# Per-row static schedule over one SBUF ring, a shared product buffer and eight hand-assigned PSUM banks, in place of the grouped tile-pool loop

A Trainium2 kernel in Tile, reviewed for correctness before it was run.

## The reference

~~~python
import numpy as np
def setup_inputs():
    batch, seq, dim = 32, 512, 1024
    return {
        "x": np.abs(np.random.randn(batch, seq, dim)).astype(np.float32) + 1e-6,
    }
def reference(x: np.ndarray) -> np.ndarray:
    return np.sum(1.0 / x, axis=-1).astype(np.float32)
import numpy as _np_drawn
_drawn = setup_inputs
def setup_inputs():
    _np_drawn.random.seed(35531676)
    return _drawn()
~~~

## The kernel before

This version passed the check below.

~~~python
from contextlib import ExitStack
import concourse.bass as bass
import concourse.tile as tile
from concourse import bass_utils, mybir
from concourse._compat import with_exitstack
from concourse.hw_specs import get_activation_tables
from concourse.masks import make_identity
@with_exitstack
def kernel_body(
    ctx: ExitStack,
    tc: tile.TileContext,
    x: bass.AP,
    out: bass.AP,
):
    nc = tc.nc
    f32 = mybir.dt.float32
    P = 128
    D = 1024
    H = D // 2
    F = 128
    S = float(2**17)
    GP, DV = nc.gpsimd, nc.vector
    A, B, C = (2, 0, GP, False), (2, 0, GP, True), (1, 1, GP, False)
    GROUPS = (
        [A, B, A, B, C, B, A, B] * 7
        + [A, B, A, B, A]
        + [(1, 0, GP, True), (1, 0, GP, False)] * 2
        + [(1, 0, GP, True), (1, 0, DV, True)]
    )
    Ln = mybir.ActivationFunctionType.Ln
    Exp = mybir.ActivationFunctionType.Exp
    mult = mybir.AluOpType.mult
    add = mybir.AluOpType.add
    x_v = x.flatten_outer_dims().rearrange("(p f) d -> p f d", p=P)
    out_v = out.flatten().rearrange("(p f) -> p f", p=P)
    act_sets = list(get_activation_tables(nc.m.arch).keys())
    nc.scalar.add_instruction(
        mybir.InstLoadActFuncSet(
            name=nc.get_next_instruction_name(),
            act_func_set_id=act_sets.index("natural_log_exp_and_others"),
            ins=[],
            outs=[],
        )
    )
    xpool = ctx.enter_context(tc.tile_pool(name="xpool", bufs=16))
    ppool = ctx.enter_context(tc.tile_pool(name="ppool", bufs=4))
    opool = ctx.enter_context(tc.tile_pool(name="opool", bufs=1))
    rpool = ctx.enter_context(
        tc.tile_pool(name="rpool", bufs=2, space=bass.MemoryType.PSUM)
    )
    spool = ctx.enter_context(
        tc.tile_pool(name="spool", bufs=2, space=bass.MemoryType.PSUM)
    )
    sums = opool.tile([P, F], f32)
    ident = opool.tile([P, P], f32)
    make_identity(nc, ident)
    c0 = 0
    for np_, ns, eng, on_pe in GROUPS:
        n = np_ + ns
        xt = xpool.tile([P, n, D], f32, tag="xt")
        nc.sync.dma_start(out=xt, in_=x_v[:, c0 : c0 + n, :])
        pr = ppool.tile([P, np_, H], f32, tag="pr")
        eng.tensor_tensor(out=pr, in0=xt[:, :np_, :H], in1=xt[:, :np_, H:], op=mult)
        if on_pe:
            sm = spool.tile([P, np_, H], f32, tag="sm")
            for j in range(np_):
                for h in range(2):
                    nc.tensor.matmul(
                        sm[:, j, :],
                        lhsT=ident,
                        rhs=xt[:, j, h * H : (h + 1) * H],
                        start=h == 0,
                        stop=h == 1,
                    )
        for j in range(np_, n):
            nc.scalar.activation(out=xt[:, j, :], in_=xt[:, j, :], func=Ln)
            nc.scalar.activation(
                out=xt[:, j, :],
                in_=xt[:, j, :],
                func=Exp,
                scale=-1.0,
                accum_out=sums[:, c0 + j : c0 + j + 1],
            )
        nc.scalar.activation(out=pr, in_=pr, func=Ln, scale=S)
        if on_pe:
            rc = pr
        else:
            rc = rpool.tile([P, np_, H], f32, tag="rc")
        nc.scalar.activation(out=rc, in_=pr, func=Exp, scale=-1.0)
        for j in range(np_):
            if on_pe:
                row, rec = rc[:, j, :], sm[:, j, :]
            else:
                row = xt[:, j, :].rearrange("p (h e) -> p h e", h=2)
                rec = rc[:, j, :].unsqueeze(1).to_broadcast([P, 2, H])
            nc.vector.tensor_tensor_reduce(
                out=row,
                in0=row,
                in1=rec,
                scale=S,
                scalar=0.0,
                op0=mult,
                op1=add,
                accum_out=sums[:, c0 + j : c0 + j + 1],
            )
        c0 += n
    assert c0 == F, c0
    nc.sync.dma_start(out=out_v, in_=sums)
_INS = ['x']
_OUTS = [((32, 512), 'float32')]
def kernel(**inputs):
    import numpy as _np
    import concourse.bacc as _bacc
    import concourse.tile as _tile
    from concourse import mybir as _mybir
    from concourse.bass_utils import run_bass_kernel_spmd as _run
    nc = _bacc.Bacc("TRN2", target_bir_lowering=False, num_devices=1)
    arrays, args = {}, []
    for name in _INS:
        a = _np.ascontiguousarray(inputs[name])
        if a.dtype.kind in "iu":
            a = a.astype(_np.int64)
        arrays[f"in_{name}_dram"] = a
        args.append(nc.dram_tensor(f"in_{name}_dram", a.shape, _mybir.dt.from_np(a.dtype), kind="ExternalInput").ap())
    for i, (shape, dtype) in enumerate(_OUTS):
        dt = _mybir.dt.from_np(_np.dtype(dtype))
        args.append(nc.dram_tensor(f"out_{i}_dram", shape, dt, kind="ExternalOutput").ap())
    with _tile.TileContext(nc) as tc:
        kernel_body(tc, *args)
    r = _run(nc, [arrays], core_ids=[0])
    got = tuple(r.results[0][f"out_{i}_dram"] for i in range(len(_OUTS)))
    return got[0]
~~~

## The change

The rewrite replaces rotating tile pools and a group table with a written plan of small operations, emitted in that order under `tc.manual_schedule()`. Input rows pass through a 40-row ring, half-row products through 22 slots of `prod`, and copies, half sums or reciprocals through eight PSUM banks named in the plan. Each row's sum of reciprocals is (x0+x1)/(x0·x1), with the division done as Exp(-Ln). The aim is to balance GpSimd, VectorE, ScalarE, TensorE and DMA row by row and to reuse each buffer as soon as its last reader has finished.

~~~diff
--- before.py
+++ after.py
@@ -17,17 +17,44 @@
     P = 128
     D = 1024
     H = D // 2
     F = 128
+    R = 40
+    NP = 22
     S = float(2**17)
-    GP, DV = nc.gpsimd, nc.vector
-    A, B, C = (2, 0, GP, False), (2, 0, GP, True), (1, 1, GP, False)
-    GROUPS = (
-        [A, B, A, B, C, B, A, B] * 7
-        + [A, B, A, B, A]
-        + [(1, 0, GP, True), (1, 0, GP, False)] * 2
-        + [(1, 0, GP, True), (1, 0, DV, True)]
-    )
+    PLAN = """
+        D8 D8 D8 D8 D8 P0+2 C3@7 S2@0 V3 L0+2 P2 S3@1 E0+2@6 P4+2 S6@2 L2+2 R0 E2+2 R1 S7@3
+        P6+2 L4+2 R2 R3 E4+2@6 L6+2 R4 P8+2 C11@5 E6+2 R5 D8 S10@0 V11 R6 L8+2 P10 S11@1 R7
+        E8+2@6 P12+2 S14@2 L10+2 R8 E10+2 R9 S15@3 P14+2 L12+2 R10 R11 E12+2@6 L14+2 R12
+        P16+2 C19@5 E14+2 R13 D8 S18@0 V19 R14 L16+2 P18 S19@1 R15 E16+2@6 P20+2 S22@2 L18+2
+        R16 E18+2 R17 S23@3 P22+2 L20+2 R18 R19 E20+2@6 L22+2 R20 D5 P24+2 C27@5 E22+2 R21
+        S26@0 V27 R22 L24+2 P26 S27@1 R23 E24+2@6 P28+2 S30@2 L26+2 R24 E26+2 R25 D6 S31@3
+        P30+2 L28+2 R26 R27 E28+2@6 L30+2 R28 E30+2 R29 P32+2 C35@5 S34@0 V35 R30 R31 L32+2
+        P34 S35@1 E32+2@6 P36+2 S38@2 L34+2 R32 D6 E34+2 R33 S39@3 P38+2 L36+2 R34 R35
+        E36+2@6 L38+2 R36 P42 C44@5 E38+2 R37 D7 C43@6 P47 V44 C46@7 V43 C41@5 R38 L47 P45
+        V46 E47 S42@0 V41 L46 P40 R39 L42+4 S43@1 E46 S44@2 E42+4 S45@3 L40+2 R42 R43 P55
+        E40+2 C53@7 R44 R45 P50 C49@6 V53 S47@0 V49 L53 P51 E53 W48 S41@1 P54 R47 L48+2
+        S40@0 D5 E48+2@6 R41 P52 L54+2 R49 P60 S57@1 L50+3 R40 W56 S56@0 P57 R48 E54+2@4 L60
+        R55 P59 S46@2 D4 L56+2 R54 P58 E50+3@5 S53@3 R46 P65 L58+2 R52 C61@4 E56+2 W62 S63@2
+        P63+2 R51 E60@7 V61 S64@6 R57 L61+2 R56 P66 L63+3 R60 S65@0 R53 L66 R50 D4 D3 S66@1
+        E61+2@3 P67 E66 R61 E63+3 S68@5 P72 R66 R62 P69 L72 S70@1 E72@7 R65 E58+2@3 P70 R63
+        S69@0 R64 W68 W71 L67+2 S67@2 R58 D3 L69+3 R59 D3 D2 D3 D2 S71@3 D3 P74 E67+2 R72
+        E69+3 P79 C75@6 R67 R68 C78@7 L79 P77 V75 S73@2 L74 V78 E79 W73 D2 L78 P76 R70 S74@4
+        E74 R71 E78@7 R69 L75+3 R78 S79@1 P80 R74 L73 C81@7 P82 E75+3@4 R79 C84@3 V81 P83
+        L80 R75 D2 S80@0 E73 V84 E80 S83@1 R76 D1 L81+4 P87 R80 P88 S85@3 R77 D2 D1 D1 E81+4
+        W85 S84@0 P86 R73 L85 R83 E85 S82@1 P89+2 L86+2 R85 R84 E86+2@6 C92@5 R82 L88+3 P91
+        R86 S81@0 D1 D1 D1 D1 D1 D1 V92 P93 E88+3@2 C95@6 R87 D1 S93@1 L91+3 W94 V95 R90
+        S91@5 L94+2 P96 R81 E91+3 R88 S92@0 P97+2 L96 R91 E94+2@6 R93 R92 E96@5 C99@4 P101
+        R94 L97+2 S101@0 V99 P100 E97+2@1 R95 S103@4 L99 P102 R97 L100+2 P103 S100@6 R96
+        L102 E100+2 R98 L103 P105 C104@7 R89 E102@5 S105@1 E103 P106 V104 E99@2 R102 L104+2
+        S106@3 P108 R99 L106 E104+2 P107 S108@5 R103 E106 R105 L107 R106 S107@1 E107 W111
+        W109 L111 W110 E111@7 S109@2 R107 L108+3 P112+2 R111 S104@1 E108+3 R101 R100 S110@0
+        P114+2 L112+2 R109 R104 E112+2@6 R108 S115@1 R110 L114+2 P116 R112 S114@0 E114+2
+        W118 W117 L116 R115 P119 S118@2 L117+2 R114 E116@6 R113 P120 E117+2 S117@0 R116 P121
+        L119+2 R118 S121@1 E119+2@6 W122 R117 L121+2 P123 S122@2 R119 E121+2 W124 R120
+        L123+2 P125 S125@0 R122 E123+2@5 R121 P126 L125 R124 S126@2 E125 P127 R123 L126
+        S127@1 E126 R125 L127 R126 E127 R127
+    """.split()
     Ln = mybir.ActivationFunctionType.Ln
     Exp = mybir.ActivationFunctionType.Exp
     mult = mybir.AluOpType.mult
     add = mybir.AluOpType.add
@@ -41,72 +68,119 @@
             ins=[],
             outs=[],
         )
     )
-    xpool = ctx.enter_context(tc.tile_pool(name="xpool", bufs=16))
-    ppool = ctx.enter_context(tc.tile_pool(name="ppool", bufs=4))
-    opool = ctx.enter_context(tc.tile_pool(name="opool", bufs=1))
-    rpool = ctx.enter_context(
-        tc.tile_pool(name="rpool", bufs=2, space=bass.MemoryType.PSUM)
+    pool = ctx.enter_context(tc.tile_pool(name="pool", bufs=1))
+    pspool = ctx.enter_context(
+        tc.tile_pool(name="pspool", bufs=1, space=bass.MemoryType.PSUM)
     )
-    spool = ctx.enter_context(
-        tc.tile_pool(name="spool", bufs=2, space=bass.MemoryType.PSUM)
-    )
-    sums = opool.tile([P, F], f32)
-    ident = opool.tile([P, P], f32)
+    ring = pool.tile([P, R, D], f32)
+    prod = pool.tile([P, NP, H], f32)
+    sums = pool.tile([P, F], f32)
+    ident = pool.tile([P, P], f32)
+    ps = pspool.tile([P, 8, H], f32)
     make_identity(nc, ident)
-    c0 = 0
-    for np_, ns, eng, on_pe in GROUPS:
-        n = np_ + ns
-        xt = xpool.tile([P, n, D], f32, tag="xt")
-        nc.sync.dma_start(out=xt, in_=x_v[:, c0 : c0 + n, :])
-        pr = ppool.tile([P, np_, H], f32, tag="pr")
-        eng.tensor_tensor(out=pr, in0=xt[:, :np_, :H], in1=xt[:, :np_, H:], op=mult)
-        if on_pe:
-            sm = spool.tile([P, np_, H], f32, tag="sm")
-            for j in range(np_):
+    def parse(tok):
+        body, _, b = tok[1:].partition("@")
+        r, _, n = body.partition("+")
+        return tok[0], int(r), int(n or 1), int(b) if b else None
+    ops = [parse(tok) for tok in PLAN]
+    pslot = {}
+    nextp = 0
+    for op, r, n, b in sorted(o for o in ops if o[0] == "L"):
+        if nextp + n > NP:
+            nextp = 0
+        for j in range(n):
+            pslot[r + j] = nextp + j
+        nextp = (nextp + n) % NP
+    def xs(r, h):
+        return ring[:, r % R, h * H : (h + 1) * H]
+    loaded = 0
+    bank, copied, halves = {}, {}, set()
+    with tc.manual_schedule():
+        for op, r, n, b in ops:
+            p = pslot.get(r)
+            if op == "D":
+                n, r = r, loaded
+                while n:
+                    a = r % R
+                    m = min(n, R - a)
+                    nc.sync.dma_start(
+                        out=ring[:, a : a + m, :], in_=x_v[:, r : r + m, :]
+                    )
+                    r, n = r + m, n - m
+                loaded = r
+            elif op == "P":
+                while n:
+                    a, p = r % R, pslot[r]
+                    m = min(n, R - a)
+                    nc.gpsimd.tensor_tensor(
+                        out=prod[:, p : p + m, :],
+                        in0=ring[:, a : a + m, :H],
+                        in1=ring[:, a : a + m, H:],
+                        op=mult,
+                    )
+                    r, n = r + m, n - m
+            elif op == "C":
+                copied[r] = b
+                nc.tensor.matmul(
+                    ps[:, b, :], lhsT=ident, rhs=xs(r, 1), start=True, stop=True
+                )
+            elif op in "WV":
+                in1 = xs(r, 1) if op == "W" else ps[:, copied[r], :]
+                nc.vector.tensor_tensor(
+                    out=prod[:, p, :], in0=xs(r, 0), in1=in1, op=mult
+                )
+            elif op == "S":
+                bank[r] = b
+                halves.add(r)
                 for h in range(2):
                     nc.tensor.matmul(
-                        sm[:, j, :],
+                        ps[:, b, :],
                         lhsT=ident,
-                        rhs=xt[:, j, h * H : (h + 1) * H],
+                        rhs=xs(r, h),
                         start=h == 0,
                         stop=h == 1,
                     )
-        for j in range(np_, n):
-            nc.scalar.activation(out=xt[:, j, :], in_=xt[:, j, :], func=Ln)
-            nc.scalar.activation(
-                out=xt[:, j, :],
-                in_=xt[:, j, :],
-                func=Exp,
-                scale=-1.0,
-                accum_out=sums[:, c0 + j : c0 + j + 1],
-            )
-        nc.scalar.activation(out=pr, in_=pr, func=Ln, scale=S)
-        if on_pe:
-            rc = pr
-        else:
-            rc = rpool.tile([P, np_, H], f32, tag="rc")
-        nc.scalar.activation(out=rc, in_=pr, func=Exp, scale=-1.0)
-        for j in range(np_):
-            if on_pe:
-                row, rec = rc[:, j, :], sm[:, j, :]
-            else:
-                row = xt[:, j, :].rearrange("p (h e) -> p h e", h=2)
-                rec = rc[:, j, :].unsqueeze(1).to_broadcast([P, 2, H])
-            nc.vector.tensor_tensor_reduce(
-                out=row,
-                in0=row,
-                in1=rec,
-                scale=S,
-                scalar=0.0,
-                op0=mult,
-                op1=add,
-                accum_out=sums[:, c0 + j : c0 + j + 1],
-            )
-        c0 += n
-    assert c0 == F, c0
-    nc.sync.dma_start(out=out_v, in_=sums)
+            elif op == "L":
+                pg = prod[:, p : p + n, :]
+                nc.scalar.activation(out=pg, in_=pg, func=Ln, scale=S)
+            elif op == "E":
+                pg = prod[:, p : p + n, :]
+                rc = pg
+                if b is not None:
+                    rc = ps[:, b : b + n, :]
+                    for j in range(n):
+                        bank[r + j] = b + j
+                nc.scalar.activation(out=rc, in_=pg, func=Exp, scale=-1.0)
+            elif op == "R":
+                other = ps[:, bank[r], :]
+                if r in halves:
+                    row = prod[:, p, :]
+                else:
+                    row = ring[:, r % R, :].rearrange("p (h e) -> p h e", h=2)
+                    other = other.unsqueeze(1).to_broadcast([P, 2, H])
+                nc.vector.tensor_tensor_reduce(
+                    out=row,
+                    in0=row,
+                    in1=other,
+                    scale=S,
+                    scalar=0.0,
+                    op0=mult,
+                    op1=add,
+                    accum_out=sums[:, r : r + 1],
+                )
+            elif op == "X":
+                row = ring[:, r % R, :]
+                nc.scalar.activation(out=row, in_=row, func=Ln)
+                nc.scalar.activation(
+                    out=row,
+                    in_=row,
+                    func=Exp,
+                    scale=-1.0,
+                    accum_out=sums[:, r : r + 1],
+                )
+        nc.sync.dma_start(out=out_v, in_=sums)
 _INS = ['x']
 _OUTS = [((32, 512), 'float32')]
 def kernel(**inputs):
     import numpy as _np
~~~

## The check

The check is the build for the chip, then a run in the instruction-level simulator with its race detector on. The run must end, and the outputs must be finite and agree with the reference within bounds. The ways it can end:

A. it passes
B. a data race: two accesses to the same memory (SBUF, PSUM or DRAM) that nothing orders, a PSUM bank conflict among them
C. a semaphore race: a wait that different increments can meet, or an increment or clear that is not ordered with a wait and can change what the wait sees
D. deadlock or hang: instructions wait on each other for ever, whether the build finds the cycle, the simulator stops, or the run times out
E. NaN or inf turns up in an output or on the way
F. wrong values: finite, but they differ from the reference by more than the check allows
G. a read of memory that was never written or still holds another tile's data, or an access out of bounds
H. the build refuses the kernel: no space, an operand or instruction that the hardware rules do not allow, or a check of the builder such as low-precision accumulation
I. the chip stops the program with an error

## The review, before the run

Every buffer is now a single tile, so Tile derives semaphores from overlapping accesses in plan order. A plan token that reuses a slot too early is therefore not a race. It is an ordered overwrite, so plan order must be checked for each buffer.

**Space.** `ring` takes 160 KiB, `prod` 44 KiB, and `sums` and `ident` 0.5 KiB each. That is 205 KiB against about 208 KiB usable on trn2 (the Trainium skill, "SBUF — State Buffer"). `ps` fills exactly the eight PSUM banks. Tight, but it fits.

**Ring.** The D counts sum to 128, and each reload follows the last reader of the row 40 earlier. For example, `R5 D8`, `R13 D8`, `R20 D5`, `S40@0 D5` and `R50 D4` each load after the last reader. `R58 D3`, `W73 D2` and `R87 D1` do the same. Every row is loaded well before its first P, C, S or W. No P or D crosses the ring's end. Safe.

**PSUM banks.** Following each bank through the plan, every S, C or E@ comes after the R or V of the previous user. E50+3@5 follows R55, R48 and R49. E75+3@4 follows R74, R68 and V75. E88+3@2 follows R73, R85 and R75. The two matmuls of an S are adjacent with `start=h == 0`, so no group is cut. Only VectorE reads `ps`. Safe.

**Per-row order.** Every row has its product before L, L before E, and E (and S where used) before R. Rows with a plain E all have an S, so `bank[r]` exists. P pairs lie in contiguous slots.

**Product slots.** Slots are given in row order by `sorted(o for o in ops if o[0] == "L")`, not in plan order. A row with an S keeps its slot until R, because E works in place (`rc = pg`) and R reads `row = prod[:, p, :]`. A row with E@ frees its slot at E.

- Rows 0–21 take slots 0–21, and rows 22–39 take slots 0–17.
- L40+2 takes slots 18 and 19.
- L42+4 would need slots 20–23. `if nextp + n > NP` sends it to slot 0, and slots 20 and 21 are skipped.
- Rows 42–59 then take slots 0–17, and L60 takes slot 18.

Rows 40 and 60 therefore share slot 18, only 20 rows apart. The plan around them reads `S40@0 D5 E48+2@6 R41 P52 L54+2 R49 P60 S57@1 L50+3 R40 W56`. P60 stands before R40, and row 40 is in `halves`, so its reciprocal is still in slot 18.

In order, E40+2 leaves 1/(S·p40) in slot 18. P60 overwrites it with x0·x1 of row 60. R40 then multiplies that by row 40's half sum and scales by 2^17. Column 40 of `sums` comes out near 7e7 where a correct value is in the thousands.

R40 also writes its product back with `out=row`, destroying row 60's product before L60 runs. Column 60 then comes out too small by about the factor 2^17.

All of this stays positive and finite: Ln sees at most about 1e12. Tile orders P60 after E40 and R40 after P60, so the race detector has nothing to report. Two of 128 columns are wrong on every partition.

The other reuses of `prod` hold, for example R41 before V61, R53 before P74, R56 before P77, R73 before V95 and R100 before W122.

**Numerics elsewhere.** The scale S, the Ln/Exp pair and the fp32 identity matmul are unchanged. The V path copies one half through the PE in fp32.

**Deadlock.** With one buffer per tile and all waits pointing backwards in plan order, no cycle can form.

Least trust: `P60` ahead of `R40` on slot 18.

Chances: A 4%, B 2%, C 1%, D 1%, E 1%, F 86%, G 1%, H 4%, I 0%.

Forecast: F.

## The result

The version gave wrong values.

~~~text
output 0 (32, 512): relative error 1.839e+02 (under 2e-2 is asked for); farthest at (23, 40): 79520000.0 for 7493.6640625
~~~

## The repair

A later version passed the same check. Against the failing version:

~~~diff
--- before.py
+++ after.py
@@ -22,37 +22,38 @@
     NP = 22
     S = float(2**17)
     PLAN = """
-        D8 D8 D8 D8 D8 P0+2 C3@7 S2@0 V3 L0+2 P2 S3@1 E0+2@6 P4+2 S6@2 L2+2 R0 E2+2 R1 S7@3
-        P6+2 L4+2 R2 R3 E4+2@6 L6+2 R4 P8+2 C11@5 E6+2 R5 D8 S10@0 V11 R6 L8+2 P10 S11@1 R7
-        E8+2@6 P12+2 S14@2 L10+2 R8 E10+2 R9 S15@3 P14+2 L12+2 R10 R11 E12+2@6 L14+2 R12
-        P16+2 C19@5 E14+2 R13 D8 S18@0 V19 R14 L16+2 P18 S19@1 R15 E16+2@6 P20+2 S22@2 L18+2
-        R16 E18+2 R17 S23@3 P22+2 L20+2 R18 R19 E20+2@6 L22+2 R20 D5 P24+2 C27@5 E22+2 R21
-        S26@0 V27 R22 L24+2 P26 S27@1 R23 E24+2@6 P28+2 S30@2 L26+2 R24 E26+2 R25 D6 S31@3
-        P30+2 L28+2 R26 R27 E28+2@6 L30+2 R28 E30+2 R29 P32+2 C35@5 S34@0 V35 R30 R31 L32+2
-        P34 S35@1 E32+2@6 P36+2 S38@2 L34+2 R32 D6 E34+2 R33 S39@3 P38+2 L36+2 R34 R35
-        E36+2@6 L38+2 R36 P42 C44@5 E38+2 R37 D7 C43@6 P47 V44 C46@7 V43 C41@5 R38 L47 P45
-        V46 E47 S42@0 V41 L46 P40 R39 L42+4 S43@1 E46 S44@2 E42+4 S45@3 L40+2 R42 R43 P55
-        E40+2 C53@7 R44 R45 P50 C49@6 V53 S47@0 V49 L53 P51 E53 W48 S41@1 P54 R47 L48+2
-        S40@0 D5 E48+2@6 R41 P52 L54+2 R49 P60 S57@1 L50+3 R40 W56 S56@0 P57 R48 E54+2@4 L60
-        R55 P59 S46@2 D4 L56+2 R54 P58 E50+3@5 S53@3 R46 P65 L58+2 R52 C61@4 E56+2 W62 S63@2
-        P63+2 R51 E60@7 V61 S64@6 R57 L61+2 R56 P66 L63+3 R60 S65@0 R53 L66 R50 D4 D3 S66@1
-        E61+2@3 P67 E66 R61 E63+3 S68@5 P72 R66 R62 P69 L72 S70@1 E72@7 R65 E58+2@3 P70 R63
-        S69@0 R64 W68 W71 L67+2 S67@2 R58 D3 L69+3 R59 D3 D2 D3 D2 S71@3 D3 P74 E67+2 R72
-        E69+3 P79 C75@6 R67 R68 C78@7 L79 P77 V75 S73@2 L74 V78 E79 W73 D2 L78 P76 R70 S74@4
-        E74 R71 E78@7 R69 L75+3 R78 S79@1 P80 R74 L73 C81@7 P82 E75+3@4 R79 C84@3 V81 P83
-        L80 R75 D2 S80@0 E73 V84 E80 S83@1 R76 D1 L81+4 P87 R80 P88 S85@3 R77 D2 D1 D1 E81+4
-        W85 S84@0 P86 R73 L85 R83 E85 S82@1 P89+2 L86+2 R85 R84 E86+2@6 C92@5 R82 L88+3 P91
-        R86 S81@0 D1 D1 D1 D1 D1 D1 V92 P93 E88+3@2 C95@6 R87 D1 S93@1 L91+3 W94 V95 R90
-        S91@5 L94+2 P96 R81 E91+3 R88 S92@0 P97+2 L96 R91 E94+2@6 R93 R92 E96@5 C99@4 P101
-        R94 L97+2 S101@0 V99 P100 E97+2@1 R95 S103@4 L99 P102 R97 L100+2 P103 S100@6 R96
-        L102 E100+2 R98 L103 P105 C104@7 R89 E102@5 S105@1 E103 P106 V104 E99@2 R102 L104+2
-        S106@3 P108 R99 L106 E104+2 P107 S108@5 R103 E106 R105 L107 R106 S107@1 E107 W111
-        W109 L111 W110 E111@7 S109@2 R107 L108+3 P112+2 R111 S104@1 E108+3 R101 R100 S110@0
-        P114+2 L112+2 R109 R104 E112+2@6 R108 S115@1 R110 L114+2 P116 R112 S114@0 E114+2
-        W118 W117 L116 R115 P119 S118@2 L117+2 R114 E116@6 R113 P120 E117+2 S117@0 R116 P121
-        L119+2 R118 S121@1 E119+2@6 W122 R117 L121+2 P123 S122@2 R119 E121+2 W124 R120
-        L123+2 P125 S125@0 R122 E123+2@5 R121 P126 L125 R124 S126@2 E125 P127 R123 L126
-        S127@1 E126 R125 L127 R126 E127 R127
+        D8 D8 D8 D8 D8 P0+2 C3@7 S2@0 V3 L0+2@0 P2 S3@1 E0+2@6 P4+2 S6@2 L2+2@2 R0 E2+2 R1
+        S7@3 P6+2 L4+2@4 R2 R3 E4+2@6 L6+2@6 R4 P8+2 C11@5 E6+2 R5 D8 S10@0 V11 R6 L8+2@8
+        P10 S11@1 R7 E8+2@6 P12+2 S14@2 L10+2@10 R8 E10+2 R9 S15@3 P14+2 L12+2@12 R10 R11
+        E12+2@6 L14+2@14 R12 P16+2 C19@5 E14+2 R13 D8 S18@0 V19 R14 L16+2@16 P18 S19@1 R15
+        E16+2@6 P20+2 S22@2 L18+2@18 R16 E18+2 R17 S23@3 P22+2 L20+2@20 R18 R19 E20+2@6
+        L22+2@0 R20 P24+2 C27@5 E22+2 R21 D8 S26@0 V27 R22 L24+2@2 P26 S27@1 R23 E24+2@6
+        P28+2 S30@2 L26+2@4 R24 E26+2 R25 S31@3 P30+2 L28+2@6 R26 R27 E28+2@6 L30+2@8 R28
+        E30+2 P32+2 C35@5 R29 D8 S34@0 V35 R30 R31 L32+2@10 P34 S35@1 E32+2@6 P36+2 S38@2
+        L34+2@12 R32 E34+2 R33 S39@3 P38+2 L36+2@14 R34 R35 E36+2@6 L38+2@16 R36 E38+2 R37
+        D6 P40+2 C43@6 R38 S42@0 R39 V43 L40+2@18 P42 S43@1 E40+2@6 P44+2 S46@2 L42+2@20 R40
+        E42+2 R41 D5 S47@3 P46+2 L44+2@0 R42 R43 E44+2@6 L46+2@2 R44 P48+2 C51@5 E46+2 R45
+        D5 S50@0 V51 R46 L48+2@4 P50 S51@1 R47 E48+2@6 P52+2 S54@2 L50+2@6 R48 E50+2 R49
+        S55@3 P54+2 L52+2@8 R50 R51 E52+2@6 L54+2@10 R52 D5 P56+2 C59@5 E54+2 R53 D3 S58@0
+        V59 R54 L56+2@12 P58 S59@1 R55 E56+2@6 P60+2 S62@2 L58+2@14 R56 E58+2 R57 D4 S63@3
+        P62+2 L60+2@16 R58 R59 E60+2@6 L62+2@18 R60 P64+2 C67@5 E62+2 R61 D3 S66@0 V67 R62
+        L64+2@20 P66 S67@1 R63 E64+2@6 P68+2 S70@2 L66+2@0 R64 E66+2 R65 D3 S71@3 P70+2
+        L68+2@2 R66 R67 C75@7 E68+2@5 S74@0 P72+2 V75 L70+2@4 R68 D3 E70+2 S75@1 R69 D3
+        L72+2@6 P74 R70 E72+2@6 R71 P76+2 L74+2@8 R72 S78@2 E74+2 R73 D3 P78+2 S79@3
+        L76+2@10 R74 R75 E76+2@6 C81@5 W82 L78+2@12 P80 R76 D2 L82@14 V81 E78+2 P85+3 S83@0
+        R77 D2 D1 E82@6 L80+2@15 R78 S87@1 R82 E80+2@4 R79 S84@2 L85+3@17 P83+2 R81 R80 D1
+        D1 D1 D1 D1 E85+3 S85@3 D1 P90 L83+2@20 R87 C91@7 R85 P92 L90@0 C88@6 V91 E83+2
+        S92@1 V88 P89 L91@3 R84 E90@7 R83 P94 S86@2 D1 D1 L88+2@4 R90 E91 W93 S93@0 E88+2@6
+        W95 R86 L92+2@1 R89 S91@2 E92+2 P96 R88 C99@7 R92 L94+3@6 P97+2 S99@3 R91 V99
+        E94+3@4 R93 W100 S100@1 L97+2@9 P102 R94 L99+2@14 S101@0 R95 P101 E99+2 R96 S102@2
+        P103 L101+2@11 R100 R99 E97+2@6 P104+2 S105@1 L103@16 R97 E101+2 S104@3 R98
+        L104+2@20 P108 R101 E103@7 S107@4 W106 E104+2 W107 R103 L106+3@17 S106@0 P111 R105
+        E106+3 R104 S108@1 R102 P109+2 L111@13 R106 E111@7 R107 R108 C112@6 L109+2@4 P114
+        R111 S114@0 E109+2@4 V112 P113 L114@0 R109 S115@1 L112+2@1 P115 R110 E114 P116
+        S116@2 E112+2@6 R114 W117 L115+2@6 P118 R113 C119@5 E115+2 S119@0 R112 P120
+        L117+2@14 V119 E117+2@6 S121@3 W121 R115 L119+3@8 P122 R118 S120@1 R117 E119+3 P123
+        R116 S124@4 L122+2@20 P124 R121 R120 E122+2@6 W125 S125@2 R119 L124+2@11 P126 R123
+        S126@0 E124+2 P127 R122 L126@3 R125 S127@1 E126 R124 L127@16 R126 E127 R127
     """.split()
     Ln = mybir.ActivationFunctionType.Ln
     Exp = mybir.ActivationFunctionType.Exp
@@ -84,14 +85,7 @@
         r, _, n = body.partition("+")
         return tok[0], int(r), int(n or 1), int(b) if b else None
     ops = [parse(tok) for tok in PLAN]
-    pslot = {}
-    nextp = 0
-    for op, r, n, b in sorted(o for o in ops if o[0] == "L"):
-        if nextp + n > NP:
-            nextp = 0
-        for j in range(n):
-            pslot[r + j] = nextp + j
-        nextp = (nextp + n) % NP
+    pslot = {r + j: b + j for op, r, n, b in ops if op == "L" for j in range(n)}
     def xs(r, h):
         return ring[:, r % R, h * H : (h + 1) * H]
     loaded = 0
~~~

## Which parts matter

Each of these was run through the same check:

- only the part of the repair at lines 25 to 55 (from `D8 D8 D8 D8 D8 P0+2 C3@7 S2@0 V3 L0+2 P2 S3@1 E0+2@6 P4+2 S6@2 L2+2 R0`) of the failing version: passed the check

## Why

The cause is a slot of `prod` that is handed to a second row while the first row still needs it. Slots come from `for op, r, n, b in sorted(o for o in ops if o[0] == "L"):`, which walks rows in numeric order. The operations are emitted in the order of `PLAN`. Nothing in the code checks that a slot's old row has had its last read before the new row writes.

The arithmetic:

- Rows 0 to 21 take slots 0 to 21, and rows 22 to 39 take slots 0 to 17.
- `L40+2` takes slots 18 and 19.
- `L42+4` starts with `nextp` at 20. Since 24 > 22, `if nextp + n > NP:` sends it to slot 0 and slots 20 and 21 are skipped.
- Rows 42 to 59 then fill slots 0 to 17, so `L60` gets slot 18, the slot of row 40.

The plan has `E40+2` with no bank, so `rc = pg` leaves row 40's scaled reciprocal in slot 18. `S40@0` puts row 40 into `halves`, so R40 reads `row = prod[:, p, :]`. Between them stands `P60`, in `R49 P60 S57@1 L50+3 R40`. P60 replaces the reciprocal with the products of row 60. R40 then multiplies those by row 40's half sums and by S.

For half-normal inputs the mean product is about 0.64 and the mean half sum about 1.6. So 512 terms times 131072 give about 6.8e7. The tool reports 79520000.0 for 7493.6640625 at (23, 40). Flat index 23·512 + 40 is 92·128 + 40, which is partition 92, column 40 of `sums`.

By the code, column 60 should be wrong too. R40 writes `out=row` over slot 18 before `L60` reads it. The message names only the farthest element and does not show this.

The part run decides which lines of the repair matter. The new `PLAN` alone, with the old allocator kept, passed. In that plan row 40 is finished by `E40+2@6` and R40 reads the ring. All its L groups up to row 79 come in pairs, so the old allocator no longer skips slots at `L42+2`. Slot 18 then passes from row 40 to row 62, whose `P62+2` stands well after R40. This is a cure: the overwrite is gone.

The replacement of the allocator by `pslot = {r + j: b + j ...}` was not needed for this pass. It lets each L token name its slot, so slots can follow the plan's order. It could not have been applied alone, because the old L tokens have no `@` and `b` would be `None`.

A much smaller repair that the slot map and the plan's order support is to move `P60` to just after `R40` in the failing plan. L60 comes later still. This was not run.

The evidence does not settle how the 1.839e+02 is normalised. It is not the ratio at the element named, which would be about 10,600.

## On a chip

Yes: the overwrite is in the program itself, P60 before R40 on one slot of `prod`, so a chip that runs the operations in that order also gets these sums wrong, and the overwrite itself gives it no reason to report an error. This rests on the code and the simulator's values; no chip run is shown.

## The review in hindsight

The review named both the cause and the outcome. The deciding step was to compute the slot map with real numbers, including the two slots skipped at `L42+4`, and then to search the plan for the old row's last read: "Rows 40 and 60 therefore share slot 18, only 20 rows apart."

It also saw that with single tiles and dependencies taken in plan order, an early reuse is an ordered overwrite. That led it to wrong values instead of a race. Its estimate of "near 7e7" for column 40 fits the reported 79520000.0.

Its statement on column 60 follows from `out=row` and the place of `L60`, but the tool message neither confirms nor denies it.

## What to carry to other kernels

When a kernel takes its order of operations from a table and its buffer slots from a separate rule, compute the slot map and check every reuse: the old row's last read must stand before the new row's first write in program order. Look hardest where the allocator wraps early, because skipped slots shorten the reuse distance below the buffer's size. A race detector gives no help when the overwrite is ordered; here the fault showed only as wrong values in the comparison with the reference.
